# A change to a kernel

A Trainium2 kernel in raw Bass. Each change is traced through the code before it is run; then its result is given, and at the end why.

## The inputs

From the reference program:

~~~python
D_MODEL = 1024
BATCH = 1
SEQ = 256
DEPTH = 1
GRID_W = 64
CTX_LEN = 256
N_HEADS = 16
Q_RANK = 256
KV_RANK = 128
NOPE_DIM = 64
ROPE_DIM = 32
V_DIM = 64
ROPE_THETA = 10000.0
Q_BLOCK = 128
ATTN_SCALE = (NOPE_DIM + ROPE_DIM) ** -0.5
CONV_CH = D_MODEL
CONV_WIDTH = 31
CONV_HALF = CONV_WIDTH // 2
P_HEADS = 8
N_KEYS = 128
N_EXPERTS = N_KEYS * N_KEYS
P_DK = 256
P_TOPK = 16
P_CHUNK = 128
EPS = 1e-6
OFF_Q = 0
OFF_KV = Q_RANK
OFF_CONV = Q_RANK + KV_RANK + ROPE_DIM
OFF_GATE = OFF_CONV + 2 * CONV_CH
N_IN = OFF_GATE + 2 * D_MODEL
CHUNK = 64
QBLOCK = 128
SB_HEADS = 8
SB_HEAD_DIM = 64
SB_WIDTH = SB_HEADS * SB_HEAD_DIM
HG_HEADS = 8
HG_KDIM = 64
HG_VDIM = 64
HG_WIDTH = HG_HEADS * HG_KDIM
HG_VWIDTH = HG_HEADS * HG_VDIM
N_BRANCHES = 2
N_GROUPS = 4
EXPERTS_PER_GROUP = 4
N_EXPERTS_2 = N_GROUPS * EXPERTS_PER_GROUP
TOP_K_INNER = 2
D_EXPERT = 512
IN_COLS = 3 * SB_WIDTH + 2 * HG_WIDTH + 2 * HG_VWIDTH + N_BRANCHES * D_MODEL
_drawn_inputs = setup_inputs
def setup_inputs(seed=0):
    out = dict(first_inputs(seed))
    for name, value in second_inputs(seed + 1).items():
        if name != "x":
            out[name + "_2"] = value
    return out
def setup_inputs(seed=0):
    import zlib
    import numpy as np
    out = dict(_drawn_inputs(seed))
    spreads = {}
    factors = {'q_norm_g': 8.0,
     'kv_norm_g': 3.707,
     'conv_b': 2.738,
     'conv_ln_g': 2.699,
     'conv_ln_b': 5.574,
     'ln1_g_2': 3.234,
     'hg_norm_g_2': 15.208,
     'hg_lb_logits_2': 6.24,
     'b_router_expert_2': 59.312,
     'final_g_2': 7.487,
     'ln2_g_2': 8.0,
     'b_router_group_2': 8.0}
    for name, (base, spread) in spreads.items():
        noise = np.random.default_rng([zlib.crc32(name.encode()), seed]).standard_normal(out[name].shape)
        drawn = base * np.exp(spread * noise) if base else spread * noise
        out[name] = __import__('jax').numpy.asarray(drawn.astype(out[name].dtype))
    for name, factor in factors.items():
        out[name] = (out[name] * factor).astype(out[name].dtype)
    return out
~~~

## The kernel

This version passes the check below. Parts that the changes do not touch are left out, as marked.

~~~python
from contextlib import ExitStack
import numpy as np
import concourse.bass as bass
from concourse import mybir
F32 = mybir.dt.float32
I32 = mybir.dt.int32
U32 = mybir.dt.uint32
ALU = mybir.AluOpType
ACT = mybir.ActivationFunctionType
AX = mybir.AxisListType
P = 128
D = 1024
T = 256
TT = T // P
K = D // P
EPS = 1e-6
SLOT = 4096
RING = 3
GRID_W = 64
HEADS, NOPE, ROPE, VD = 16, 64, 32, 64
Q_RANK, KV_RANK = 256, 128
ATTN_SCALE = (NOPE + ROPE) ** -0.5
# ... lines 23 to 28 stand in the diff
NEXP = GROUPS * PER_GROUP
PAIRS = NEXP // 2
SEAT = 64
ROUNDS = T // SEAT
# ... lines 33 to 38 left out
                  ("hg_g", 4), ("lb0", 4), ("lb1", 4), ("ln2_g", K), ("final_g2", K)):
    VEC[_name] = (_at, _n)
    _at += _n
# ... lines 42 to 48 stand in the diff
STATS = ["x", "ctx", "q", "kv", "mean", "var", "x1", "x2", "xb", "hg0", "hg1", "x3", "x4"]
def attention_order():
    n_units = HEADS * TT
# ... lines 52 to 67 left out
def tile_plan():
    readers, first = [], {}
# ... lines 70 to 85 left out
    at = {}
# ... lines 87 to 108 left out
def build(nc, w, out):
    readers, TILE, ATT = tile_plan()
    order = attention_order()
    with ExitStack() as ctx:
        def sb(name, shape, dt=F32):
            return ctx.enter_context(nc.sbuf_tensor(name, shape, dt))
        def sem(name):
            return ctx.enter_context(nc.semaphore(name))
        ring = [sb(f"ring{i}", [P, SLOT]) for i in range(RING)]
        xT = sb("xT", [P, K, T])
        hT = sb("hT", [P, K, T])
# ... lines 120 to 123 left out
        pick = sb("pick", [P, 3, T])
# ... lines 125 to 131 left out
        psD = [ctx.enter_context(nc.psum_tensor(f"psD{i}", [P, 512], F32)) for i in range(4)]
        psY = ctx.enter_context(nc.psum_tensor("psY", [P, 2048], F32))
        ident, ones, iota = cst[:, 0:128], cst[:, 128:256], cst[:, 256:384]
# ... lines 135 to 138 left out
        def ar(at, *shape):
            n = int(np.prod(shape))
            v = arena[:, at:at + n]
            if len(shape) == 2:
                v = v.rearrange("p (a b) -> p a b", a=shape[0])
            if len(shape) == 3:
                v = v.rearrange("p (a b c) -> p a b c", a=shape[0], b=shape[1])
            return v
# ... lines 147 to 152 left out
        qT, kT, V = ar(14336, HEADS, T), ar(18432, HEADS, 2 * T), ar(26624, 4, D)
# ... lines 154 to 157 left out
        attnT = ar(4096, K, T)
        ypad, cacc, csig = ar(6144, 2, 288), ar(6720, 2, T), ar(7232, 3, T)
        krope = ar(3072, 2 * T)
# ... lines 161 to 184 stand in the diff
        cst2 = ar(896, 3, P)
        tri_lt, tri_gt, blk64 = cst2[:, 0, :], cst2[:, 1, :], cst2[:, 2, :]
        reset = ar(1280, 1024)
# ... lines 188 to 218 left out
        w_loaded = [sem(f"w_loaded{i}") for i in range(RING)]
        w_used = sem("w_used")
# ... lines 221 to 223 left out
        tile_free = {"act": sem("tile_free_act"), "dve": sem("tile_free_dve")}
# ... lines 225 to 243 left out
        x_ready = sem("x_ready")
        qp_ready, sc_ready = sem("qp_ready"), sem("sc_ready")
        dmax_ready, gexp_ready, idx_ready = sem("dmax_ready"), sem("gexp_ready"), sem("idx_ready")
# ... lines 247 to 252 stand in the diff
        lb_exp, lb_ready = sem("lb_exp"), sem("lb_ready")
        dl_ready, el_ready, xl_ready = sem("dl_ready"), sem("el_ready"), sem("xl_ready")
        zabs, sp_ready, nk_ready, arg_ready, a_exp, a_masked = (
# ... lines 256 to 268 left out
        PEER0, MOE0 = STREAM["peer"], STREAM["moe"]
        @block.sync
        def _(sp):
            def load(idx, src, n=SLOT):
                if idx >= RING:
                    sp.wait_ge(w_used, idx - RING + 1)
                sp.dma_start(ring[idx % RING][:, 0:n], src).then_inc(w_loaded[idx % RING], 16)
            for i in range(4):
                load(STREAM["mod1"] + i, w["w_mod"][i])
            for i in range(5):
                load(STREAM["w_in"] + i, w["w_in"][i])
            for i in range(4):
                load(STREAM["gate_mod2"] + 3 * i, w["w_in"][5 + i])
                for j in range(2):
                    load(STREAM["gate_mod2"] + 3 * i + 1 + j, w["w_mod"][4 + 2 * i + j])
            load(STREAM["w_uq"], w["w_uq"])
            load(STREAM["w_ukv"], w["w_ukv"], 2048)
            for i in range(4):
                load(STREAM["merge"] + i, w["w_o" if i % 2 == 0 else "w_pw"][i // 2])
            for i in range(2):
                load(STREAM["w_out"] + i, w["w_out"][i])
# ... lines 290 to 302 stand in the diff
            load(STREAM["branch2"] + 1, w["w_bhg"])
            for i in range(2):
                load(STREAM["w_out2"] + i, w["w_out2"][i])
            used = (2, 2, 4, 4, 5, 6)
            def expert_load(j, src):
                sp.dma_start(mslot[j][:, 0:SLOT], src).then_inc(m_loaded[j], 16)
            for j in range(3):
                sp.wait_ge(w_used, MOE0 + j - RING + 1)
                expert_load(j, w["experts"][j])
            sp.wait_ge(x_ready, 25)
            for j in range(3, 6):
                expert_load(j, w["experts"][j])
            sp.wait_ge(rounds_ready, 1)
            turns = sp.value_load(rounds[0:1, 1:2], min_val=PAIRS, max_val=PAIRS * ROUNDS)
            with sp.Fori(1, turns) as n:
                for j in range(6):
                    sp.wait_ge(m_used, n * 6 + (used[j] - 6))
                    expert_load(j, w["experts"][bass.ds(n % PAIRS * 6 + j, 1)].rearrange("a p n -> (a p) n"))
            sp.wait_ge(out_ready, K)
            sp.dma_start(out, hT[:].rearrange("p k t -> p (k t)")).then_inc(stored, 16)
            sp.wait_ge(stored, 16)
        @block.tensor
        def _(pe):
            def use(idx):
                pe.wait_ge(w_loaded[idx % RING], 16 * (idx // RING + 1))
                return ring[idx % RING]
            def tile(n):
                if n >= 4:
                    who = readers[n - 4]
                    pe.wait_ge(tile_free[who], readers[:n - 3].count(who))
                return psD[n % 4]
            def group(dst, pairs, frees=0):
                for i, (a, b) in enumerate(pairs):
                    last = nc.tensor.matmul(dst, a, b, start=(i == 0), stop=(i == len(pairs) - 1))
                    if i == 0 and frees:
                        last.then_inc(w_used, frees)
                return last
            def stat(name, lhs, parts, n=T, frees=0):
# ... lines 341 to 343 left out
                group(aux(i % 2)[:, 0:n], [(lhs, x) for x in parts], frees).then_inc(stat_ready, 1)
# ... lines 345 to 351 left out
            def modulation(b, idx, frees):
# ... lines 353 to 356 left out
                for k in range(K):
                    at = 32 * (k % 4)
                    last = nc.tensor.matmul(ps[at:at + 2, :], cS[:, k, :], wt[:, k * 512:(k + 1) * 512],
                                            start=k < 4, stop=k >= 4)
                    if k == 0 and frees:
                        last.then_inc(w_used, frees)
                last.then_inc(mparts_ready, 1)
            def modulation_sums(n, b):
                ps = tile(n)
                for i in range(2):
                    pe.wait_ge(mparts_copied, b + i + 1)
                    for f in range(4):
                        at = 8 * i + 2 * f
# ... lines 370 to 373 left out
            def pair(n, wt, f, src, frees=0):
                ps = tile(n)
                group(ps[:, 0:T], proj(wt, f, src), frees)
                group(ps[:, T:2 * T], proj(wt, f + 1, src)).then_inc(tile_ready, 1)
# ... lines 378 to 399 left out
            for i in range(4):
                at = STREAM["gate_mod2"] + 3 * i
# ... lines 402 to 411 left out
            for m in range(8):
                ps = tile(TILE["q"] + m)
                group(ps[:, 0:T], proj(wt, 2 * m, cqn, 2048, 2), 1 if m == 0 else 0)
                group(ps[:, T:2 * T], proj(wt, 2 * m + 1, cqn, 2048, 2)).then_inc(tile_ready, 1)
            wt = use(STREAM["w_ukv"])
            pe.wait_ge(qkv_norm_ready, 3)
            for h in range(HEADS):
                ps = tile(TILE["k"] + h)
                group(ps[0:NOPE, :], [(wt[:, h * NOPE:(h + 1) * NOPE], ckvn)]).then_inc(tile_ready, 1)
            for n in range(8):
                ps = tile(TILE["v"] + n)
                group(ps[:, :], [(ckvn[:, (n // 2) * P:(n // 2 + 1) * P],
                                  wt[:, D + (n % 2) * 512:D + (n % 2 + 1) * 512])]).then_inc(tile_ready, 1)
# ... lines 425 to 432 left out
            for kind, n in order:
                if kind == "S":
                    h, t = divmod(n, TT)
                    ps = tile(ATT[kind, n])
                    group(ps[:, :], [(qT[0:96, h, t * P:(t + 1) * P], kT[0:96, h, :])]).then_inc(tile_ready, 1)
# ... lines 438 to 453 left out
            for m in range(8):
                wa = use(STREAM["merge"] + 2 * (m // 4))
                ps = tile(TILE["merge"] + m)
                group(ps[:, 0:T], proj(wa, m % 4, attnT), 2 if m == 4 else 0)
                wc = use(STREAM["merge"] + 2 * (m // 4) + 1)
                group(ps[:, T:2 * T], proj(wc, m % 4, convz)).then_inc(tile_ready, 1)
# ... lines 460 to 466 left out
            for m in range(8):
                wt = use(STREAM["w_pq"] + m // 2)
                pair(TILE["pq"] + m, wt, 2 * (m % 2), hT, 1 - m % 2)
            wt = use(STREAM["keys"])
            pe.wait_ge(qp_ready, 8)
            for n in range(8):
                t, g = divmod(n, 4)
                ps = tile(TILE["scores"] + n)
                for j in range(4):
                    hp = 4 * g + j
                    last = group(ps[:, j * P:(j + 1) * P],
# ... lines 478 to 496 stand in the diff
                    last.then_inc(gb_done, 1)
            def expert_u(wt, half, bank, frees):
                group(psD[bank][:, 0:T], [(wt[:, half * D + k * P:half * D + (k + 1) * P], hT[:, k, :])
                                          for k in range(K)], frees).then_inc(u_done, 1)
            def expert_v(wt, half, buf):
                for m in range(K):
                    last = nc.tensor.matmul(psY[:, m * T:(m + 1) * T],
# ... lines 504 to 514 stand in the diff
                        pe.wait_ge(w_loaded[nxt % RING], it * 16 + 16 * (nxt // RING + 1))
                    pe.wait_ge(gelu_done, it * 6 + (c + 2))
# ... lines 517 to 526 stand in the diff
            stat("x2", ones, chunks(sq2), frees=1)
            pe.wait_ge(sq_ready, 8)
            stat("xb", ones, chunks(sq2))
            pe.wait_ge(h_ready, 3)
            for m in range(4):
                wt = use(STREAM["w_in2"] + m // 2)
                pair(TILE["qks"] + m, wt, 2 * (m % 2), hT, 1 if m == 2 else 0)
            def by_token(n, wt, t, frees):
                ps = tile(n)
                group(ps[:, :], [(hT[:, k, t * P:(t + 1) * P], wt[:, k * 512:(k + 1) * 512]) for k in range(K)],
# ... lines 537 to 542 left out
            for kind, n in second_order():
# ... lines 544 to 550 left out
                elif kind == "z":
# ... lines 552 to 554 left out
                    group(ps[:, T:3 * P], [(ks[lo:lo + SBD, hp, P:T], qs[lo:lo + SBD, hp, P:T])]).then_inc(tile_ready, 1)
# ... lines 556 to 563 left out
            at = TILE["hglev"]
# ... lines 565 to 602 left out
            pe.wait_ge(tile_free["dve"], readers[:TILE["hglev"] + 34].count("dve"))
# ... lines 604 to 611 left out
            for m in range(8):
                ps = tile(TILE["merge2"] + m)
                group(ps[:, 0:T], proj(wa, m, ysb, D, 4), 1 if m == 0 else 0)
                group(ps[:, T:2 * T], proj(wc, m, ohg, D, 4)).then_inc(tile_ready, 1)
# ... lines 616 to 664 left out
            turns = pe.value_load(rounds[0:1, 1:2], min_val=PAIRS, max_val=PAIRS * ROUNDS)
# ... lines 666 to 710 left out
        def _(act):
# ... lines 712 to 716 left out
            def fn(dst, src, f, **kw):
                return nc.scalar.activation(dst, src, f, **kw)
            def flat(a):
                return a.rearrange("p a t -> p (a t)")
# ... lines 721 to 744 left out
            def modulation_parts(b):
                act.wait_ge(mparts_ready, b + 1)
                fn(mparts[:, b % 2, :], aux(2 + b % 2), ACT.Copy).then_inc(mparts_copied, 1)
            def modulation_out(n, b):
                ps = take(n)
                fn(flat(mod[:, 4 * b:4 * b + 8, :]), ps[:, 0:16], ACT.Copy).then_inc(tile_free["act"], 1)
# ... lines 751 to 755 left out
            fn(flat(cq), ps[:, :], ACT.Copy).then_inc(tile_free["act"], 1)
            for i in range(2):
# ... lines 758 to 760 left out
                fn(krope[64:hi, i * T:(i + 1) * T], ps[64:hi, T:2 * T], ACT.Copy).then_inc(tile_free["act"], 1)
# ... lines 762 to 773 left out
            for i in range(4):
                for m, n in ((2 * i, f"gate{i}"), (2 * i + 1, f"gate{i}b")):
                    ps = take(TILE[n])
                    fn(flat(gates[:, 2 * m:2 * m + 2, :]), ps[:, :], ACT.Sigmoid).then_inc(tile_free["act"], 1)
# ... lines 778 to 782 left out
            for h in range(HEADS):
                ps = take(TILE["k"] + h)
                fn(kT[0:NOPE, h, :], ps[0:NOPE, :], ACT.Copy).then_inc(tile_free["act"], 1)
            act.wait_ge(tile_free["act"], readers[:TILE["k"] + HEADS].count("act"))
            act.sem_inc(k_ready, HEADS)
            for n in range(8):
                ps = take(TILE["v"] + n)
                fn(V[:, n // 2, (n % 2) * 512:(n % 2 + 1) * 512], ps[:, :], ACT.Copy).then_inc(tile_free["act"], 1)
            act.wait_ge(tile_free["act"], readers[:TILE["v"] + 8].count("act"))
            act.sem_inc(v_ready, 8)
# ... lines 793 to 800 left out
            def turned(n):
# ... lines 802 to 805 left out
                fn(PT[:, h % 2, :, t * P:(t + 1) * P], aux(2 + n % 2).rearrange("p (j q) -> p j q", j=4),
                   ACT.Copy).then_inc(pt_copied, 1)
            n_units = HEADS * TT
            for n in range(n_units + 1):
                if n < n_units:
# ... lines 811 to 817 left out
                    act.sem_inc(tile_free["act"], 1)
# ... lines 819 to 821 left out
            square(flat(sq), xT[:].rearrange("p a b -> p (a b)"))
            root()
            for m in range(8):
                ps = take(TILE["pq"] + m)
                fn(flat(qpT[:, 2 * m:2 * m + 2, :]), ps[:, :], ACT.Copy).then_inc(tile_free["act"], 1)
            act.wait_ge(tile_free["act"], readers[:TILE["pq"] + 8].count("act"))
            act.sem_inc(qp_ready, 8)
            for n in range(8):
                t, g = divmod(n, 4)
                ps = take(TILE["scores"] + n)
                fn(sc[:, t, 4 * g:4 * g + 4, :].rearrange("p a b -> p (a b)"), ps[:, :],
# ... lines 833 to 838 stand in the diff
                fn(g, g, ACT.Exp).then_inc(gexp_ready, 1)
# ... lines 840 to 853 stand in the diff
                    fn(gel[:, j, :], psD[j][:, 0:T], ACT.Gelu).then_inc(gelu_done, 1)
            act.wait_ge(x_ready, 16)
            act.dma_start(arena[:, 0:896], w["lmask"].bitcast(F32)).then_inc(in_cst2, 16)
            act.dma_start(arena[:, 896:1280], w["cst2"]).then_inc(in_cst2, 16)
            act.dma_start(reset, w["reset"]).then_inc(in_cst2, 16)
            square(flat(sq2), xT[:].rearrange("p a b -> p (a b)"))
# ... lines 860 to 866 left out
            for m in range(4):
                ps = take(TILE["qks"] + m)
                dst = (qs if m < 2 else ks)[:, 2 * (m % 2):2 * (m % 2) + 2, :]
                fn(flat(dst), ps[:, :], ACT.Copy, scale=SBD ** -0.5 if m < 2 else 1.0).then_inc(tile_free["act"], 1)
            act.wait_ge(tile_free["act"], readers[:TILE["qks"] + 4].count("act"))
            act.sem_inc(blk2["qks"], 4)
            for t in range(TT):
                ps = take(TILE["vs"] + t)
                fn(vs[:, t, :], ps[:, :], ACT.Copy).then_inc(tile_free["act"], 1)
            places = [(d, i) for d in (qh, fh, ih, gh) for i in range(2)]
            for kind, n in second_order():
                i = TILE[f"{kind}{n}"]
                if kind == "p":
# ... lines 880 to 887 left out
                    fn(dst, ps[:, :], ACT.Copy).then_inc(tile_free["act"], 1)
                elif kind == "z":
# ... lines 890 to 895 left out
                    fn(z[:, 1, :], z[:, 1, :], ACT.Ln, bias=1.0).then_inc(sp_ready, 1)
# ... lines 897 to 899 left out
            act.wait_ge(tile_free["act"], readers[:TILE["hglev"]].count("act"))
            fn(flat(fh), flat(fh), ACT.Sigmoid).then_inc(blk2["sig"], 1)
            fn(flat(gates2), flat(gates2), ACT.Sigmoid).then_inc(blk2["gates"], 1)
            fn(flat(qh), flat(qh), ACT.Silu).then_inc(blk2["qh"], 1)
            fn(flat(gh), flat(gh), ACT.Silu).then_inc(blk2["gh"], 1)
            act.sem_inc(blk2["ih"], 2)
            act.wait_ge(f_ready, 1)
            fn(flat(lf), flat(fh), ACT.Ln).then_inc(lf_ready, 1)
            for level in range(1, 9):
                act.wait_ge(dl_ready, level)
                fn(flat(El), flat(Dl), ACT.Exp).then_inc(el_ready, 1)
            for hp in range(4):
                ps = take(TILE["osb"] + hp)
                fn(ysb[:, hp, :], ps[:, 0:T], ACT.Copy).then_inc(tile_free["act"], 1)
            for hp in range(4):
                ps = take(TILE["ohg"] + hp)
                fn(ohg[:, hp, :], ps[:, 0:T], ACT.Copy).then_inc(tile_free["act"], 1)
            act.wait_ge(tile_free["act"], readers[:TILE["ohg"] + 4].count("act"))
            act.sem_inc(osb_ready, 4)
# ... lines 919 to 923 left out
            act.dma_start(b_router, w["b_router"].broadcast_to([P, 20])).then_inc(in_router, 16)
# ... lines 925 to 927 left out
            for n in range(4):
                ps = take(TILE["hrow"] + n)
                fn(hrow[:, n // 2, (n % 2) * 512:(n % 2 + 1) * 512], ps[:, :], ACT.Copy).then_inc(tile_free["act"], 1)
# ... lines 931 to 935 left out
            turns = act.value_load(rounds[0:1, 1:2], min_val=PAIRS, max_val=PAIRS * ROUNDS)
            def seated_out(half, count):
                act.wait_ge(seated_done, count)
                fn(flat(seated[:, 4 * half:4 * half + 4, :]), psD[0][:, :], ACT.Copy).then_inc(seated_ready, 1)
            seated_out(0, 1)
            seated_out(1, 2)
            with act.Fori(0, turns) as n:
                for side, bank in ((0, 1), (1, 3)):
                    act.wait_ge(gu_done, n * 2 + (side + 1))
                    fn(sgl[64:128, side, :], psD[bank][0:64, :], ACT.Silu).then_inc(silu_done, 1)
                seated_out(0, n * 2 + 3)
                act.wait_ge(hidT_done, n + 1)
                fn(flat(hidT), psD[2][:, :], ACT.Copy).then_inc(hidT_ready, 1)
                seated_out(1, n * 2 + 4)
                for side, bank in ((0, 1), (1, 3)):
                    act.wait_ge(down_done, n * 2 + (side + 1))
                    fn(yrow[64 * side:64 * (side + 1), 0:512], psD[bank][0:64, :], ACT.Copy).then_inc(yrow_act, 1)
# ... lines 953 to 956 left out
        def _(pool):
            pool.wait_ge(rstd_ready, 2)
            r = wk(512, T).rearrange("p (a t) -> p a t", a=1).broadcast_to([P, K, T])
# ... lines 960 to 964 left out
                                               mod[:, k, 1:2], ALU.mult, ALU.add)
            last.then_inc(ctx_norm_ready, 1)
            pool.wait_ge(krope_ready, 1)
# ... lines 968 to 973 stand in the diff
            def seq(ins):
                step[0] += 1
                ins.then_inc(dve_step, 1)
# ... lines 977 to 981 left out
            def take(n):
                dve.wait_ge(tile_ready, n + 1)
                return psD[n % 4]
            tt, ts, stt = nc.vector.tensor_tensor, nc.vector.tensor_scalar, nc.vector.scalar_tensor_tensor
            def flat(a):
                return a.rearrange("p a t -> p (a t)")
# ... lines 988 to 990 left out
            def inverse(name, dim, n=T):
# ... lines 992 to 995 left out
                ts(wk(0, n), aux(i % 2)[:, 0:n], 1.0 / dim, EPS, ALU.mult, ALU.add).then_inc(stat_used, 1)
# ... lines 997 to 1002 left out
            nc.vector.memset(psY[:, 1024:2048], 0.0).then_inc(mparts_zero, 1)
# ... lines 1004 to 1022 left out
            for m in range(K):
# ... lines 1024 to 1028 left out
                dve.sem_inc(glu_used, 1)
# ... lines 1030 to 1049 left out
            dve.wait_ge(tile_free["act"], readers[:TILE["mod2_3"] + 1].count("act"))
# ... lines 1051 to 1063 left out
            ts(wk(0, T), aux(STATS.index("mean") % 2)[:, 0:T], 1.0 / D, None, ALU.mult).then_inc(stat_used, 1)
            dve.wait_ge(stat_used, STATS.index("mean") + 1)
            tt(convz, convz, over(wk(0, T), K), ALU.subtract).then_inc(convc_ready, 1)
# ... lines 1067 to 1076 left out
            for n in range(n_units + 1):
                if n < n_units:
                    ps = take(ATT["S", n])
                    seq(nc.vector.tensor_reduce(row_max[:, n:n + 1], ps[:, :], AX.X, ALU.max))
                    ts(row_bias[:, n:n + 1], row_max[:, n:n + 1], -ATTN_SCALE, None, ALU.mult).then_inc(nbias, 1)
                if n:
# ... lines 1083 to 1085 left out
                    ts(Pb[:, i % 2, :], Pb[:, i % 2, :], row_inv[:, i:i + 1], None, ALU.mult).then_inc(p_ready, 1)
# ... lines 1087 to 1091 left out
            def merge(first, g, pairs, dst):
                for m in range(8):
                    ps = take(first + m).rearrange("p (a t) -> p a t", a=2)
                    tt(pairs[:, m % 2], ps, g[:, m], ALU.mult).then_inc(tile_free["dve"], 1)
                    dve.wait_ge(tile_free["dve"], readers[:first + m + 1].count("dve"))
                    tt(dst[:, m, :], pairs[:, m % 2, 0, :], pairs[:, m % 2, 1, :], ALU.add).then_inc(merged_ready, 1)
            merge(TILE["merge"], gp, mpair, merged)
            for m in range(4):
# ... lines 1100 to 1105 left out
                dve.sem_inc(tile_free["dve"], 1)
# ... lines 1107 to 1116 left out
            normed(6, hT, lambda k: gx[:, 2, k:k + 1], lambda k: mod[:, 24 + k, 0:1]).then_inc(h_ready, 1)
# ... lines 1118 to 1125 left out
            for t in range(TT):
# ... lines 1127 to 1142 left out
                tt(gt, bt, bt[:, :, 0:1].broadcast_to([P, PH, TOPK]), ALU.subtract).then_inc(dmax_ready, 1)
# ... lines 1144 to 1151 left out
                for j, eq in enumerate((eqa, eqb)):
# ... lines 1153 to 1159 left out
                    mark(nc.vector.tensor_reduce(chosen[:, j, t * P:(t + 1) * P], eq, AX.X, ALU.add))
                dve.wait_ge(gexp_ready, t + 1)
                gs = gate_sum[:, t * PH:(t + 1) * PH]
# ... lines 1163 to 1165 left out
                tt(gt, gt, gs.rearrange("p (h a) -> p h a", a=1).broadcast_to([P, PH, TOPK]),
                   ALU.mult).then_inc(chosen_ready, 1)
            for t in range(TT):
                ps = take(TILE["trans"] + t)
                nc.vector.tensor_copy(pick[:, :, t * P:(t + 1) * P],
# ... lines 1171 to 1197 stand in the diff
            m0, d0, d1 = lbv[:, 0, :], lbv[:, 1, :], lbv[:, 2, :]
            seq(tt(m0, vcol("lb0", 0, 4), vcol("lb1", 0, 4), ALU.max))
            mark(tt(d0, vcol("lb0", 0, 4), m0, ALU.subtract))
            seq(tt(d1, vcol("lb1", 0, 4), m0, ALU.subtract))
            dve.sem_inc(lb_ready, 1)
            dve.wait_ge(x_ready, 16)
            inverse("x2", D)
            normed(7, xT, lambda k: vcol("final_g", k)).then_inc(x_ready, 1)
            dve.wait_ge(x_ready, 17)
            inverse("xb", D)
            normed(8, hT, lambda k: vcol("ln1_g", k)).then_inc(h_ready, 1)
# ... lines 1209 to 1218 left out
            for kind, n in second_order():
                i = TILE.get(f"{kind}{n}")
                z = sbz[:, n % 2]
                if kind == "z":
# ... lines 1223 to 1226 left out
                    dve.wait_ge(tile_free["dve"], readers[:i + 1].count("dve"))
                    tt(diagonal(z[:, 3, :]), diagonal(z[:, 3, :]), tri2, ALU.mult).then_inc(nk_ready, 1)
                elif kind == "l":
                    ps = take(i)
                    dve.wait_ge(dve_step, step[0])
                    tt(z[:, 4, :], z[:, 2, :], ps[:, 0:3 * P], ALU.subtract).then_inc(arg_ready, 1)
                    dve.wait_ge(arg_ready, n + 1)
                    dve.sem_inc(tile_free["dve"], 1)
# ... lines 1235 to 1243 left out
            ts(flat(kh), flat(fh), -1.0, 1.0, ALU.mult, ALU.add).then_inc(f_ready, 1)
            dve.wait_ge(lf_ready, 1)
            seq(nc.vector.tensor_tensor_scan(flat(cum), reset, flat(lf), 0.0, ALU.mult, ALU.add))
            at = TILE["hglev"]
            dve.wait_ge(f_ready, 1)
            dve.wait_ge(blk2["qh"], 1)
            def weights(level):
                if level >= 2:
                    dve.wait_ge(el_ready, level - 1)
                if level <= 6:
# ... lines 1254 to 1258 left out
                    tt(d[:, :, 1, :], v[:, :, 1, :], mid, ALU.subtract).then_inc(dl_ready, 1)
# ... lines 1260 to 1331 left out
            iota4 = iota[:, 0:4].rearrange("p (a n) -> p a n", a=1).broadcast_to([P, TT, 4])
# ... lines 1333 to 1390 left out
            dve.wait_ge(tile_free["dve"], readers.count("dve"))
# ... lines 1392 to 1406 left out
            tt(hots, iota64, seat0, ALU.is_equal).then_inc(hot_ready, 1)
            nc.vector.memset(psY[:, :], 0.0).then_inc(y_zero, 1)
            dve.wait_ge(rounds_ready, 1)
            turns = dve.value_load(rounds[0:1, 1:2], min_val=PAIRS, max_val=PAIRS * ROUNDS)
            with dve.Fori(0, turns) as n:
# ... lines 1412 to 1415 left out
                tt(hots, iota64, by_seat(seat, n + 1), ALU.is_equal).then_inc(hot_ready, 1)
# ... lines 1417 to 1421 left out
                nc.vector.tensor_copy(yrow[0:64, 512:D], psD[1][64:128, :]).then_inc(yrow_dve, 1)
                dve.wait_ge(hotT_done, n + 1)
                nc.vector.tensor_copy(hotT, psD[0][:, 0:T]).then_inc(hotT_ready, 1)
                dve.wait_ge(down_done, n * 2 + 2)
                nc.vector.tensor_copy(yrow[64:128, 512:D], psD[3][64:128, :]).then_inc(yrow_dve, 1)
            dve.wait_ge(scattered, turns)
            for k in range(K):
                tt(xT[:, k, :], psY[:, k * T:(k + 1) * T], xT[:, k, :], ALU.add).then_inc(x_ready, 1)
# ... lines 1430 to 1432 left out
            for k in range(K):
                stt(hT[:, k, :], xT[:, k, :], vcol("final_g2", k), r, ALU.mult, ALU.mult).then_inc(out_ready, 1)
# ... lines 1435 to 1461 left out
def pack(i):
    def a(name):
        return np.asarray(i[name], np.float32)
# ... lines 1465 to 1470 left out
    g0 = c0 + 2 * D
    order = list(range(kv0 + KV_RANK)) + list(range(kv0 + 64, r0)) + list(range(r0, c0)) + list(r0 + swap)
    for m in range(K):
        order += list(range(c0 + m * P, c0 + (m + 1) * P)) + list(range(c0 + D + m * P, c0 + D + (m + 1) * P))
    order += list(range(g0, g0 + 2 * D))
    uq = []
    for h in range(HEADS):
# ... lines 1478 to 1488 stand in the diff
        experts[p, 2 * side] = cols(a("w_exp_gate_2")[0, e])[0]
        experts[p, 2 * side + 1] = cols(a("w_exp_up_2")[0, e])[0]
        experts[p, 4 + side] = cols(a("w_exp_down_2")[0, e], D)[0]
    lb = a("hg_lb_logits_2")
    vec = np.concatenate([feat(v) for v in (
# ... lines 1494 to 1497 left out
    router = np.concatenate([a("w_router_group_2")[0], a("w_router_expert_2")[0]], 1)
    return {
# ... lines 1500 to 1502 left out
        "w_ukv": ukv,
        "w_o": cols(a("w_o_mla")[0]),
        "w_pw": cols(a("w_pw")[0]),
# ... lines 1506 to 1512 stand in the diff
        "w_out2": cols(a("w_out_2")[0]),
        "experts": experts.reshape(3 * NEXP, P, SLOT),
        "cT": np.stack([feat(c), feat(a("c_ctx"))], 2).reshape(P, 2 * K),
        "xT": x.T.reshape(K, P, T).transpose(1, 0, 2).reshape(P, K * T),
        "ctxT": ctx_in.T.reshape(K, P, T).transpose(1, 0, 2).reshape(P, K * T),
        "cst": cst, "vec": vec,
        "conv_w": a("conv_w")[0].T.reshape(K, P, TAPS).transpose(1, 0, 2).reshape(P, K * TAPS),
        "lmask": lmask, "cst2": cst2, "reset": reset,
        "w_router": router.reshape(K, P, 20).transpose(1, 0, 2).reshape(P, 160),
        "b_router": np.concatenate([a("b_router_group_2")[0], a("b_router_expert_2")[0]])[None],
# ... lines 1523 to 1535 left out
~~~

## The check

Each version is built for the chip and then run in the instruction-level simulator with its race detector on. The run must end, and the outputs must be finite and agree with the reference within bounds. A version can fail by a data race, a semaphore race, a deadlock, NaN or inf, wrong values, a read of memory that it has not written, or a refusal by the build. The simulator fills memory that was never written with NaN and refuses most reads of bytes that still belong to an earlier tile. The race detector takes semaphore waits and drains, with what follows from them, as order. Queue order serves between TensorE's matmuls and transposes, except in the row-tile case below; on another engine it does not order a compute instruction's write after an earlier compute instruction's read, whatever the distance. It also counts as data races, when nothing orders them, two engines on one PSUM bank and 32-partition quadrant, reads included; two matmuls from different row tiles of one tiling mode into one bank and quadrant; and two Pool instructions in which different Q7 cores both read or both write the same 16 partitions, the cores being counted from each operand's start partition. A wait on an engine's compute instruction covers its earlier compute instructions. Most reads of SBUF or PSUM bytes last written under another tensor's name are refused, padding included.

## Change 1, to the kernel above

~~~diff
--- before.py
+++ after.py
@@ -23,6 +23,8 @@
 TAPS = 31
 HALF = TAPS // 2
 PH, TOPK, NKEYS = 8, 16, 128
+EARLY = 36
+MAIN = NKEYS - EARLY
 SBH, SBD = 8, 64
 CHUNK = 64
 GROUPS, PER_GROUP = 4, 4
@@ -42,7 +44,8 @@
 NVEC = _at
 STREAM, BLOCKS = {}, 0
 for _name, _n in (("mod1", 4), ("w_in", 5), ("gate_mod2", 12), ("w_uq", 1), ("w_ukv", 1),
-                  ("merge", 4), ("w_out", 2), ("w_pq", 4), ("keys", 1), ("peer", 64),
+                  ("merge", 4), ("w_out", 2), ("w_pq", 4), ("keys", 1), ("early_u", EARLY // 4),
+                  ("early_v", EARLY // 4), ("peer", MAIN // 2),
                   ("w_in2", 11), ("branch2", 2), ("w_out2", 2), ("moe", 48)):
     STREAM[_name] = BLOCKS
     BLOCKS += _n
@@ -161,24 +164,26 @@
         rt1, rt2 = ar(0, 2, 2 * T), ar(1024, 2, 2 * T)
         merged = ar(14336, K, T)
         mpair = ar(16384, 2, 2, T)
-        qpT = ar(0, 16, T)
-        sc = ar(4096, TT, 16, NKEYS)
-        sc2 = ar(8192, 16, NKEYS)
-        sv, sf = ar(10240, TT * 16, TOPK), ar(10752, TT * 16, TOPK)
-        si = ar(11264, TT * 16, TOPK).bitcast(U32)
-        cand = ar(11776, TT * PH, 256)
-        cand2 = ar(15872, PH, 256)
-        best, ci = ar(17920, TT * PH, TOPK), ar(18176, TT * PH, TOPK).bitcast(U32)
-        cif, cjf = ar(18432, TT * PH, TOPK), ar(18688, TT * PH, TOPK)
-        cij = ar(18944, 2, TT * PH * TOPK).bitcast(U32)
-        chosen = ar(19456, 3, TT * PH * TOPK)
-        eqa, eqb = ar(20480, PH * TOPK, TOPK), ar(22528, PH * TOPK, TOPK)
+        R0 = EARLY * T
+        sc = ar(R0, TT, 16, NKEYS)
+        sc2 = ar(R0 + 4096, 16, NKEYS)
+        sv, sf = ar(R0 + 6144, TT * 16, TOPK), ar(R0 + 6656, TT * 16, TOPK)
+        si = ar(R0 + 7168, TT * 16, TOPK).bitcast(U32)
+        cand = ar(R0 + 7680, TT * PH, 256)
+        cand2 = ar(R0 + 11776, PH, 256)
+        best, ci = ar(R0 + 13824, TT * PH, TOPK), ar(R0 + 14080, TT * PH, TOPK).bitcast(U32)
+        cif, cjf = ar(R0 + 14336, TT * PH, TOPK), ar(R0 + 14592, TT * PH, TOPK)
+        cij = ar(R0 + 14848, 2, TT * PH * TOPK).bitcast(U32)
+        chosen = ar(R0 + 15360, 3, TT * PH * TOPK)
+        eqa, eqb = ar(R0 + 16384, PH * TOPK, TOPK), ar(R0 + 18432, PH * TOPK, TOPK)
+        qpT = ar(R0 + 16384, 16, T)
         gate_all = ar(0, NKEYS, T)
         conv_w = pick[:].rearrange("p a t -> p (a t)")[:, 0:K * TAPS]
         xn = ar(14336, K, T)
         csq = ar(12288, K, T)
         one_a, one_b = work[:, 0:1024].rearrange("p (b t e) -> p b t e", b=2, t=4), \
             work[:, 1024:2048].rearrange("p (b t e) -> p b t e", b=2, t=4)
+        iota4 = iota.rearrange("p (a e) -> p a e", a=1).broadcast_to([P, 4, P])
         gel = work[:, 0:512].rearrange("p (b t) -> p b t", b=2)
         wgt = work[:, 512:1024].rearrange("p (b t) -> p b t", b=2)
         lmask = ar(0, LEVELS, P).bitcast(U32)
@@ -247,6 +252,8 @@
         chosen_ready, pick_ready = sem("chosen_ready"), sem("pick_ready")
         a_ready, b_ready, gb_done, gate_copied = sem("a_ready"), sem("b_ready"), sem("gb_done"), sem("gate_copied")
         y_zero = sem("y_zero")
+        early_done, early_ready, early_gated = sem("early_done"), sem("early_ready"), sem("early_gated")
+        b_diff, b_square = sem("b_diff"), sem("b_square")
         u_done, gelu_done, wgt_done, v_done = sem("u_done"), sem("gelu_done"), sem("wgt_done"), sem("v_done")
         blk2 = {n: sem("r2_" + n) for n in ("qks", "vs", "qh", "sig", "ih", "gh", "gates")}
         f_ready, lf_ready, hgsum_ready = sem("f_ready"), sem("lf_ready"), sem("hgsum_ready")
@@ -290,13 +297,16 @@
             for i in range(4):
                 load(STREAM["w_pq"] + i, w["w_pq"][i])
             load(STREAM["keys"], w["keys"], 2048)
-            with sp.Fori(0, 21) as it:
-                for j in range(RING):
-                    sp.wait_ge(w_used, it * RING + (PEER0 + j - RING + 1))
-                    slot = (PEER0 + j) % RING
-                    sp.dma_start(ring[slot][:], w["tables"][bass.ds(it * RING + j, 1)]
-                                 .rearrange("a p n -> (a p) n")).then_inc(w_loaded[slot], 16)
-            load(PEER0 + 63, w["tables"][63])
+            for name, src in (("early_u", "early_u"), ("early_v", "early_v"), ("peer", "tables")):
+                at, n = STREAM[name], w[src].shape[0]
+                with sp.Fori(0, n // RING) as it:
+                    for j in range(RING):
+                        sp.wait_ge(w_used, it * RING + (at + j - RING + 1))
+                        slot = (at + j) % RING
+                        sp.dma_start(ring[slot][:], w[src][bass.ds(it * RING + j, 1)]
+                                     .rearrange("a p n -> (a p) n")).then_inc(w_loaded[slot], 16)
+                for i in range(n - n % RING, n):
+                    load(at + i, w[src][i])
             for i in range(11):
                 load(STREAM["w_in2"] + i, w["w_in2"][i])
             load(STREAM["branch2"], w["w_bsb"])
@@ -478,19 +488,39 @@
                                  [(qpT[:, hp, t * P:(t + 1) * P], wt[:, hp * P:(hp + 1) * P])],
                                  1 if n + j == 0 else 0)
                 last.then_inc(tile_ready, 1)
+            E0 = STREAM["early_u"]
+            pe.wait_ge(tile_free["act"], readers[:TILE["scores"] + 8].count("act"))
+            pe.sem_inc(early_ready, 2)
+            with pe.Fori(0, EARLY // 12) as it:
+                for j in range(6):
+                    slot = (E0 + j // 2) % RING
+                    if j % 2 == 0:
+                        pe.wait_ge(w_loaded[slot], it * 16 + 16 * ((E0 + j // 2) // RING + 1))
+                    pe.wait_ge(early_ready, it * 6 + (j + 1))
+                    for i in range(2):
+                        at = (2 * (j % 2) + i) * D
+                        last = group(psD[j % 2][:, i * T:(i + 1) * T],
+                                     [(ring[slot][:, at + k * P:at + (k + 1) * P], hT[:, k, :]) for k in range(K)],
+                                     1 if (j % 2) + i == 0 else 0)
+                    last.then_inc(early_done, 1)
+            pe.wait_ge(early_ready, EARLY // 2 + 2)
             for t in range(TT):
                 pe.wait_ge(chosen_ready, t + 1)
                 ps = tile(TILE["trans"] + t)
                 for j in range(3):
                     last = nc.tensor.transpose(ps[:, j * P:(j + 1) * P], chosen[:, j, t * P:(t + 1) * P], ident)
+                    if t + j == 0:
+                        last.then_inc(w_used, 1)
                 last.then_inc(tile_ready, 1)
             pe.wait_ge(pick_ready, 2)
+            pe.sem_inc(early_gated, 2)
             pe.sem_inc(gb_done, 2)
             with pe.Fori(0, T // 8) as it:
                 for j in range(2):
                     pe.wait_ge(a_ready, it * 2 + (j + 1))
                     pe.wait_ge(b_ready, it * 2 + (j + 1))
                     pe.wait_ge(gate_copied, it * 2 + (j + 1))
+                    pe.wait_ge(early_gated, it * 2 + (j + 1))
                     for i in range(4):
                         last = nc.tensor.matmul(psD[2 + j][:, i * P:(i + 1) * P], one_a[:, j, i, :],
                                                 one_b[:, j, i, :], start=True, stop=True)
@@ -504,11 +534,26 @@
                                             wt[:, (2 + half) * D + m * P:(2 + half) * D + (m + 1) * P],
                                             wgt[:, buf, :], start=False, stop=False, skip_group_check=True)
                 last.then_inc(v_done, 1)
+            pe.wait_ge(y_zero, 1)
+            pe.wait_ge(early_gated, T // 4 + 2)
+            V0 = STREAM["early_v"]
+            with pe.Fori(0, EARLY // 12) as it:
+                for j in range(12):
+                    slot = (V0 + j // 4) % RING
+                    if j % 4 == 0:
+                        pe.wait_ge(w_loaded[slot], it * 16 + 16 * ((V0 + j // 4) // RING + 1))
+                    for m in range(K):
+                        last = nc.tensor.matmul(psY[:, m * T:(m + 1) * T],
+                                                ring[slot][:, (j % 4) * D + m * P:(j % 4) * D + (m + 1) * P],
+                                                gate_all[:, bass.ds(it * 12 + j, 1), :].rearrange("p a t -> p (a t)"),
+                                                start=False, stop=False, skip_group_check=True)
+                        if m == 7 and j % 4 == 3:
+                            last.then_inc(w_used, 1)
             pe.sem_inc(v_done, 2)
-            pe.wait_ge(y_zero, 1)
             wt = use(PEER0)
             expert_u(wt, 0, 0, 0)
-            with pe.Fori(0, 21) as it:
+            turns = (MAIN // 2 - 1) // RING
+            with pe.Fori(0, turns) as it:
                 for c in range(2 * RING):
                     if c % 2:
                         nxt = PEER0 + (c + 1) // 2
@@ -517,10 +562,10 @@
                     expert_u(ring[(PEER0 + (c + 1) // 2) % RING], (c + 1) % 2, (c + 1) % 2, 1 - c % 2)
                     pe.wait_ge(wgt_done, it * 6 + (c + 3))
                     expert_v(ring[(PEER0 + c // 2) % RING], c % 2, c % 2)
-            last_slot = ring[(PEER0 + 63) % RING]
-            pe.wait_ge(gelu_done, 128)
+            last_slot = ring[(PEER0 + MAIN // 2 - 1) % RING]
+            pe.wait_ge(gelu_done, MAIN)
             expert_u(last_slot, 1, 1, 1)
-            for c in range(126, 128):
+            for c in range(MAIN - 2, MAIN):
                 pe.wait_ge(wgt_done, c + 3)
                 expert_v(last_slot, c % 2, c % 2)
             pe.wait_ge(sq_ready, 7)
@@ -833,6 +878,11 @@
                    ACT.Copy).then_inc(tile_free["act"], 1)
             act.wait_ge(tile_free["act"], readers[:TILE["scores"] + 8].count("act"))
             act.sem_inc(sc_ready, 1)
+            with act.Fori(0, EARLY // 12) as it:
+                for j in range(6):
+                    act.wait_ge(early_done, it * 6 + (j + 1))
+                    fn(flat(gate_all[:, bass.ds(it * 12 + 2 * j, 2), :]), psD[j % 2][:, :],
+                       ACT.Gelu).then_inc(early_ready, 1)
             for t in range(TT):
                 act.wait_ge(dmax_ready, t + 1)
                 g = chosen[:, 2, t * P:(t + 1) * P]
@@ -840,14 +890,25 @@
             by_tok = gate_all.rearrange("p e t -> p t e")
             act.wait_ge(pick_ready, 2)
             act.sem_inc(gate_copied, 2)
-            with act.Fori(0, T // 8) as it:
+            def one_hot(at, j):
+                act.wait_ge(b_square, at)
+                fn(one_b[:, j], one_b[:, j], ACT.Relu, scale=-1.0, bias=1.0).then_inc(b_ready, 1)
+            one_hot(1, 0)
+            one_hot(2, 1)
+            def gates_out(tok, j):
+                fn(by_tok[:, tok, EARLY:], psD[2 + j].rearrange("p (t e) -> p t e", t=4)[:, :, EARLY:],
+                   ACT.Copy).then_inc(gate_copied, 1)
+            with act.Fori(0, T // 8 - 1) as it:
                 for j in range(2):
                     act.wait_ge(gb_done, it * 2 + (j + 3))
-                    fn(by_tok[:, bass.ds(it * 8 + 4 * j, 4), :], psD[2 + j].rearrange("p (t e) -> p t e", t=4),
-                       ACT.Copy).then_inc(gate_copied, 1)
+                    gates_out(bass.ds(it * 8 + 4 * j, 4), j)
+                    one_hot(it * 2 + (j + 3), j)
+            for j in range(2):
+                act.wait_ge(gb_done, T // 4 + j + 1)
+                gates_out(slice(T - 8 + 4 * j, T - 4 + 4 * j), j)
             act.wait_ge(gate_copied, T // 4 + 2)
             act.sem_inc(gelu_done, 2)
-            with act.Fori(0, NKEYS // 2) as it:
+            with act.Fori(0, MAIN // 2) as it:
                 for j in range(2):
                     act.wait_ge(u_done, it * 2 + (j + 1))
                     act.wait_ge(wgt_done, it * 2 + (j + 1))
@@ -968,6 +1029,15 @@
             for j in range(2):
                 src = krope[64:96, j * T:(j + 1) * T].rearrange("p (a t) -> p a t", a=1).broadcast_to([32, HEADS, T])
                 nc.gpsimd.tensor_copy(kT[64:96, :, j * T:(j + 1) * T], src).then_inc(kr_spread, 1)
+            pool.wait_ge(pick_ready, 2)
+            with pool.Fori(0, T // 8) as it:
+                for j in range(2):
+                    pool.wait_ge(gb_done, it * 2 + (j + 1))
+                    e2 = pick[:, 1, bass.ds(it * 8 + 4 * j, 4)].rearrange("p (t a) -> p t a", a=1)
+                    nc.gpsimd.tensor_tensor(one_b[:, j], iota4, e2.broadcast_to([P, 4, P]),
+                                            ALU.subtract).then_inc(b_diff, 1)
+                    pool.wait_ge(b_diff, it * 2 + (j + 1))
+                    nc.gpsimd.tensor_tensor(one_b[:, j], one_b[:, j], one_b[:, j], ALU.mult).then_inc(b_square, 1)
         @block.vector
         def _(dve):
             step = [0]
@@ -1171,27 +1241,40 @@
                                       ps[:, 0:3 * P].rearrange("p (a t) -> p a t", a=3)).then_inc(pick_ready, 1)
             dve.wait_ge(pick_ready, 2)
             dve.sem_inc(tile_free["dve"], 2)
-            iota4 = iota.rearrange("p (a e) -> p a e", a=1).broadcast_to([P, 4, P])
-            with dve.Fori(0, T // 8) as it:
+            by_tok = gate_all.rearrange("p e t -> p t e")
+            def gate_early(tok, j):
+                a = by_tok[:, tok, 0:EARLY]
+                tt(a, psD[2 + j].rearrange("p (t e) -> p t e", t=4)[:, :, 0:EARLY], a,
+                   ALU.mult).then_inc(early_gated, 1)
+            def gate_rows(it, j):
+                for i in range(4):
+                    tok = bass.ds(it * 8 + (4 * j + i), 1)
+                    last = ts(one_a[:, j, i, :], iota, pick[:, 0, tok], pick[:, 2, tok], ALU.is_equal, ALU.mult)
+                last.then_inc(a_ready, 1)
+            dve.wait_ge(early_ready, EARLY // 2 + 2)
+            for j in range(2):
+                dve.wait_ge(gb_done, j + 1)
+                gate_rows(0, j)
+            with dve.Fori(1, T // 8) as it:
                 for j in range(2):
                     dve.wait_ge(gb_done, it * 2 + (j + 1))
-                    for i in range(4):
-                        tok = bass.ds(it * 8 + (4 * j + i), 1)
-                        last = ts(one_a[:, j, i, :], iota, pick[:, 0, tok], pick[:, 2, tok], ALU.is_equal, ALU.mult)
-                    last.then_inc(a_ready, 1)
-                    e2 = pick[:, 1, bass.ds(it * 8 + 4 * j, 4)].rearrange("p (t a) -> p t a", a=1)
-                    tt(one_b[:, j], iota4, e2.broadcast_to([P, 4, P]), ALU.is_equal).then_inc(b_ready, 1)
+                    dve.wait_ge(gate_copied, it * 2 + (j + 1))
+                    gate_early(bass.ds(it * 8 + (4 * j - 8), 4), j)
+                    gate_rows(it, j)
+            for j in range(2):
+                dve.wait_ge(gate_copied, T // 4 + j + 1)
+                gate_early(slice(T - 8 + 4 * j, T - 4 + 4 * j), j)
             dve.wait_ge(stat_used, STATS.index("x1") + 1)
             nc.vector.memset(psY[:, :], 0.0).then_inc(y_zero, 1)
             dve.wait_ge(gate_copied, T // 4 + 2)
             dve.sem_inc(wgt_done, 2)
-            with dve.Fori(0, NKEYS // 2) as it:
+            with dve.Fori(0, MAIN // 2) as it:
                 for j in range(2):
                     dve.wait_ge(gelu_done, it * 2 + (j + 3))
                     dve.wait_ge(v_done, it * 2 + (j + 1))
-                    tt(wgt[:, j, :], gel[:, j, :], gate_all[:, bass.ds(it * 2 + j, 1), :].rearrange("p a t -> p (a t)"),
+                    tt(wgt[:, j, :], gel[:, j, :], gate_all[:, bass.ds(it * 2 + (EARLY + j), 1), :].rearrange("p a t -> p (a t)"),
                        ALU.mult).then_inc(wgt_done, 1)
-            dve.wait_ge(v_done, NKEYS + 2)
+            dve.wait_ge(v_done, MAIN + 2)
             for k in range(K):
                 stt(xT[:, k, :], psY[:, k * T:(k + 1) * T], mod[:, 40 + k, 0:1], xT[:, k, :],
                     ALU.mult, ALU.add).then_inc(x_ready, 1)
@@ -1478,11 +1561,13 @@
         b = h * (NOPE + ROPE)
         uq += list(range(b, b + NOPE + ROPE)) + list(b + NOPE + swap)
     ukv = a("w_ukv")[0].reshape(P, HEADS, 2, 64).transpose(0, 2, 1, 3).reshape(P, 2 * D)
-    u = a("u_experts")[0].reshape(P, NKEYS, K, P).transpose(1, 3, 2, 0).reshape(NKEYS // 2, 2, P, D)
-    v = a("v_experts")[0].reshape(P, NKEYS, D).transpose(1, 0, 2).reshape(NKEYS // 2, 2, P, D)
-    tables = np.empty((NKEYS // 2, P, 4, D), np.float32)
-    tables[:, :, 0:2] = u.transpose(0, 2, 1, 3)
-    tables[:, :, 2:4] = v.transpose(0, 2, 1, 3)
+    u = a("u_experts")[0].reshape(P, NKEYS, K, P).transpose(1, 3, 2, 0).reshape(NKEYS, P, D)
+    v = a("v_experts")[0].reshape(P, NKEYS, D).transpose(1, 0, 2)
+    tables = np.empty((MAIN // 2, P, 4, D), np.float32)
+    tables[:, :, 0:2] = u[EARLY:].reshape(MAIN // 2, 2, P, D).transpose(0, 2, 1, 3)
+    tables[:, :, 2:4] = v[EARLY:].reshape(MAIN // 2, 2, P, D).transpose(0, 2, 1, 3)
+    early_u, early_v = (x[:EARLY].reshape(EARLY // 4, 4, P, D).transpose(0, 2, 1, 3).reshape(EARLY // 4, P, SLOT)
+                        for x in (u, v))
     experts = np.empty((PAIRS, 6, P, SLOT), np.float32)
     for e in range(NEXP):
         p, side = divmod(e, 2)
@@ -1506,7 +1591,7 @@
         "w_out": cols(a("w_out")[0]),
         "w_pq": cols(a("w_pq")[0]),
         "keys": a("sub_keys")[0].reshape(16, NKEYS, P).transpose(2, 0, 1).reshape(P, 2048),
-        "tables": tables.reshape(NKEYS // 2, P, SLOT),
+        "early_u": early_u, "early_v": early_v, "tables": tables.reshape(MAIN // 2, P, SLOT),
         "w_in2": cols(a("w_in_2")[0]),
         "w_bsb": cols(a("w_branch_sb_2")[0], D)[0],
         "w_bhg": cols(a("w_branch_hg_2")[0], D)[0],
~~~

### Trace

1. The diff in order.
- Constants: EARLY = 36, MAIN = 92. STREAM gains early_u (9 blocks) and early_v (9), and peer becomes 46.
- Arena: router buffers start at R0 = 9216, qpT moves to R0+16384, and iota4 moves up.
- Semaphores: early_done, early_ready, early_gated, b_diff and b_square are added.
- sync: three looped streams replace the old loop of 21 trips.
- tensor: an early_u loop on psD[0..1], a `w_used` increment on the first transpose, an early_gated wait, an early_v loop into psY, and a shorter peer loop.
- scalar: early Gelu into gate_all, Relu one-hot, gate copies of columns 36 and up.
- gpsimd: difference and square into one_b.
- vector: gate_early on columns 0:36, gate_rows, and the wgt index shifted by 36.
- pack: three tables.

2. Stream indices. mod1 0, w_in 4, gate_mod2 9, w_uq 21, w_ukv 22, merge 23, w_out 27, w_pq 29, keys 33, early_u 34, early_v 43, peer 52, w_in2 98. The sum 9+9+46 = 64 keeps w_in2 at 98. Loader trips: 3, 3, and 46//3 = 15 with remainder 1, so `load(at + 45)` is index 97. Slots: 34%3 = 1, 43%3 = 1, 52%3 = 1. The fixed slot per j is sound.

3. w_loaded on the tensor side. early_u waits `it * 16 + 16 * ((E0 + j // 2) // RING + 1)`. For index 34 this is 16*12 = 192, the twelfth load of slot 1 (1, 4, ..., 34). On trip 2, j=4, index 42, slot 0: 32 + 16*(36//3+1) = 240, which is load 15 of slot 0 (0, ..., 42). It agrees.

4. Early Gelu. PE adds 2 to early_ready and ACT adds 1 per pair: 3 trips of 6 make 18, so `EARLY // 2 + 2` = 20 is reached. PE at trip 0, j=2 waits for 3, the Gelu of j=0 on bank 0. ACT reads the bank after early_done. Rows 2j and 2j+1 of gate_all hold experts 0 to 35, arena 0 to 9215. Does this overlap live router data? sc starts at 9216 and hT is a separate tensor. It does not.

5. qpT 25600–29695 shares bytes with eqa and eqb. DVE's top-k work follows scores; `sc_ready` follows the ACT copies of all score tiles, which follow the PE reads of qpT. The exact DVE wait is in omitted lines, and nothing printed speaks against it.

6. Gate banks psD[2+j]: ACT reads columns 36 and up, DVE reads 0:36. The Trainium skill's PSUM page counts even read against read on one bank and quadrant as a collision. DVE at trip it waits `gate_copied, it * 2 + (j + 1)`. At it=1, j=0 this is 3: 2 initial plus ACT's first copy. PE waits for gate_copied and early_gated 3 before refilling at its own it=1. The last waits are 65 and 66, against 2+64 = 66. The two readers are ordered, and so is the rewriting.

7. one_b. Pool at it=0, j=0 waits gb_done 1, given by `pe.sem_inc(gb_done, 2)`. The difference is followed by a b_diff wait, then the square. ACT waits b_square and writes Relu(1 − d²), which is 1 only at d=0. The next overwrite waits gb_done 3, after PE read the buffer, and PE itself waited on b_ready. ACT loops 31 trips plus two one_hot calls: 2 + 62 = 64 squares consumed. Pool touches only SBUF, so none of its operands is in PSUM, which it cannot access.

8. early_v reads gate_all rows 0 to 35 after early_gated 66 and psY after y_zero. The matmuls accumulate on zeros with start=False, the seed that the Trainium skill's PSUM page calls safe. Nothing fails in the operands.

9. Now the count of `w_used`. Block b may be overwritten by load b+3, which waits for (b+3)−2 = b+1. So the count may reach b+1 only once block b has been read. Convention of the old code: the first matmul on the next block frees the previous one. w_pq at m=0, 2, 4, 6 and keys at n+j=0 follow it, so the keys matmul brings the count to 33 (block 32 freed).

10. Cross-check of that base in the old version. The peer loop had 21 trips with three increments (c even), 63; the last `expert_u(last_slot, 1, 1, 1)` 1; `stat("x2", ..., frees=1)` 1. Together 65, for blocks 33 (keys) to 97. w_in2 then frees its block 0 at m=2, count 99. The final wait `MOE0 + j - RING + 1` at j=2 asks for 113, exactly the blocks before moe. The base is exact, without spare.

11. The new version. early_u increments where `(j % 2) + i == 0`: j=0, 2, 4 on three trips, 9. The first frees keys (34), the ninth frees block 41 (42). The transpose at t+j=0 frees block 42 (43). early_v increments at `m == 7 and j % 4 == 3`, three per trip, 9, on the last reader of the block itself: blocks 43 to 51, count 52. At this point every block before peer is already free.

12. Does peer still free its predecessor? `expert_u(wt, 0, 0, 0)` adds nothing. Then c=0 calls `expert_u(..., 1 - c % 2)` with frees 1. In the old code this freed keys; now its predecessor, block 51, is already counted. The count becomes 53, claiming block 52 (peer 0). Total from keys to x2: 9+1+9+45+1+1 = 66, against 65 blocks.

13. The consequence in the loader. Index 55 is peer it=1, j=0: `sp.wait_ge(w_used, it * RING + (at + j - RING + 1))` = 3+50 = 53, slot 55%3 = 1, the slot of block 52. The increment sits on the first matmul of c=0's expert_u, which still has seven matmuls to read from ring[1]. After it come expert_v for c=0 and c=1, reading the v halves of ring[1]. The DMA into ring[1] is ordered behind none of them.

14. Could another wait delay index 55? The sync queue has only issued 52 to 54 before it, whose waits are 50 to 52, and nothing in it waits on wgt_done or v_done. In a middle trip the same lead holds: at it=7, c=0 the count is 53+21 = 74, which admits load 76 over block 73 while its v half is unread. w_loaded gives PE only arrival, not protection of the older block.

15. Weighing. The one-hot and shared-bank changes close by counts. The surplus free at peer's start is present on every schedule, and the missing order is structural. The forecast is a race between the sync DMA into ring[1] and TensorE's reads of block 52. Wrong sums could follow, but the unordered pair is met first.

Verdict before the run: it fails with a data race (chance of passing: 4 in 100).

### Result

The version failed with a data race.

~~~text
RaceCondition: Single-core race (core 0)
WRITE(ring1) without proper synchronization with prior op READ(ring1) which is PE instruction #1974, but this WRITE is only synchronized with PE instructions through #1970. The current op is SDMA packets on HWDGE queue of SP (qSPDynamicHW) engines 0,1,2,3,4,5,6,7,8,9,10,11,12,13,14,15 (#55 on engine 0).
Prior Instruction I-2197 :  PE Matmult out=[dt.float32@psD1_set:[[512, 128], [1, 256]]] in=[dt.float32@hT_set+1024:[[2048, 128], [1, 256]], dt.float32@ring1_set+1536:[[4096, 128], [1, 128]]] start_tensor_calc=False stop_tensor_calc=False tile_size=(128, 128) tile_position=(0, 0) 
Current Instruction I-205 :  SP DMACopy out=[dt.float32@ring1_set:[[4096, 128], [1, 4096]], R64[SP_bcreg0_lo:SP_bcreg0_hi]] in=[dt.float32@in_tables_set:R[SP_tmp_203][[4096, 128], [1, 4096]], R64[SP_bcreg0_lo:SP_bcreg0_hi]] queue=qSPDynamicHW mode=Copy oob_is_err=True cce_op=AluOpType.bypass single_packet=False ant_dge_precooked=True  update:S[w_loaded1]+=16
Prior Instruction Traceback:
  File
~~~

## Trying a fix

Step 12 found it. `psD1` with `ring1_set+1536` is half 1, k=4 of c=0's `expert_u`: PE #1974. The wait reaches #1970, its k=0 matmul, which frees block 52 too early. Dropping the transpose's increment restores 65; `early_v` then lags one block.

~~~diff
--- before.py
+++ after.py
@@ -510,6 +510,4 @@
                 for j in range(3):
                     last = nc.tensor.transpose(ps[:, j * P:(j + 1) * P], chosen[:, j, t * P:(t + 1) * P], ident)
-                    if t + j == 0:
-                        last.then_inc(w_used, 1)
                 last.then_inc(tile_ready, 1)
             pe.wait_ge(pick_ready, 2)
~~~

After `early_v` the count is 51, so c=0's increment makes 52 and frees block 51, already read. The total through x2 returns to 65. The risk is starvation: load 45 now waits for 43, which the end of block 43 supplies; blocks 43 and 44 need only 41 and 42, so nothing circles. A second fault in the one-hot or shared-bank order could have been hidden, but its counts close. Chance of passing: 85 in 100.

The patched version passed the check.

The pass confirms the count: with the transpose's increment gone, peer's first increment makes 52; the patched version was not run on a chip. It cures the fault. It gives up the release of block 42 before the gate loop: load 45 now waits for block 43's last matmul, and each `early_v` release comes one block later. Moving the increment of `early_v` to the first matmul on each block would regain part.

## Why change 1 failed

The rule comes from the code: `sp.wait_ge(w_used, idx - RING + 1)` lets the load of block b+3 overwrite block b at count b+1, so that count must mean that every read of block b is done. Before the change the printed increments that free a block stand on matmuls issued after its last read, and peer's first increment freed keys. A chip can meet the same race: the DMA may replace weights that TensorE has still to read, and nothing in the code holds it back.

The trace in hindsight. Steps 11 to 13 decided it, and the message confirms them. Recounted, these hold: 66 increments against 65 blocks, 53 + 21 = 74 in the middle trip, and 113 for the last wait before moe. Step 9 states the old convention too broadly: in peer the first matmul on the next block, in an odd c, frees nothing, and the release stands on that block's second half; `merge` frees two blocks at m=4. Its base of 33 also rests on increments in left-out lines; the message fits it, since load 55's wait for 53 ends at #1970. Step 5 rested on left-out lines for `qpT` beside `eqa` and `eqb`. The patched version leaves that layout, the shared gate banks and the `one_b` chain untouched and passes, which settles those doubts for the simulator only. No second fault showed.

To carry over. When a change adds or moves streams or releases in a slot ring with one running release count, recount at each seam which block every increment frees. The increment that takes the count to b+1 must come no earlier than the last read of block b. Where a block has already been counted as free, the next increment frees the block after it, and must not come before that block's last read.
